# A change to a kernel

A Trainium2 kernel in raw Bass. Each change is traced through the code before it is run; then its result is given, and at the end why.

## The inputs

From the reference program:

~~~python
D_MODEL = 1024
BATCH = 1
SEQ = 512
DEPTH = 2
DEC_BATCH = 8
DEC_SEQ = 1
PAST_LEN = 2048
PAGE_SIZE = 128
PLE_DIM = 256
N_MIXERS = 2
N_A = (DEPTH + 1) // 2
N_B = DEPTH // 2
EPS = 1e-6
ML_HEADS = 4
ML_DV = D_MODEL // ML_HEADS
ML_DK = ML_DV // 2
ML_CHUNK = 64
ML_HK = ML_HEADS * ML_DK
ML_IN = 2 * ML_HK + 2 * D_MODEL + 2 * ML_HEADS
FORGET_BIAS = 3.0
SW_HEADS = 16
SW_KV_HEADS = 4
SW_HD = D_MODEL // SW_HEADS
SW_GROUP = SW_HEADS // SW_KV_HEADS
WINDOW = 128
SW_BLOCK = WINDOW
SW_IN = (SW_HEADS + 2 * SW_KV_HEADS) * SW_HD
ROPE_THETA = 10000.0
D_FF = 2816
CONV_W = 3
kernel_name = "hybrid_mlstm_swa_convffn_decode_step"
_drawn_inputs = setup_inputs
def setup_inputs(seed: int = 0) -> dict:
    key = jax.random.key(seed)
    ks = iter(jax.random.split(key, 32))
    def nrm(shape, scale=1.0):
        return jax.random.normal(next(ks), shape, jnp.float32) * scale
    nbuf = min(WINDOW, PAST_LEN)
    D = D_MODEL
    return {
        "x_prompt": nrm((BATCH, SEQ, D)),
        "x_sample": nrm((DEC_BATCH, DEC_SEQ, D)),
        "p_prompt": nrm((DEPTH, BATCH, SEQ, PLE_DIM)),
        "p_sample": nrm((DEPTH, DEC_BATCH, DEC_SEQ, PLE_DIM)),
        "state_mlstm_C": nrm((N_A, DEC_BATCH, ML_HEADS, ML_DK, ML_DV)),
        "state_mlstm_n": nrm((N_A, DEC_BATCH, ML_HEADS, ML_DK)),
        "state_mlstm_m": nrm((N_A, DEC_BATCH, ML_HEADS)),
        "cache_swa_k": nrm((N_B, DEC_BATCH, nbuf, SW_KV_HEADS, SW_HD)),
        "cache_swa_v": nrm((N_B, DEC_BATCH, nbuf, SW_KV_HEADS, SW_HD)),
        "state_conv": nrm((DEPTH, DEC_BATCH, CONV_W - 1, 2 * D_FF)),
        "g_pre_mix": 1.0 + nrm((DEPTH, D), 0.02),
        "g_post_mix": 1.0 + nrm((DEPTH, D), 0.02),
        "g_pre_ffn": 1.0 + nrm((DEPTH, D), 0.02),
        "g_post_ffn": 1.0 + nrm((DEPTH, D), 0.02),
        "g_ple": 1.0 + nrm((DEPTH, D), 0.02),
        "ml_w_in": nrm((N_A, D, ML_IN), D ** -0.5),
        "ml_b_gate": nrm((N_A, 2 * ML_HEADS), 0.1) + jnp.repeat(jnp.array([0.0, FORGET_BIAS], jnp.float32), ML_HEADS),
        "ml_w_out": nrm((N_A, D, D), D ** -0.5),
        "sw_w_in": nrm((N_B, D, SW_IN), D ** -0.5),
        "sw_sinks": nrm((N_B, SW_HEADS), 0.5),
        "sw_w_out": nrm((N_B, SW_HEADS * SW_HD, D), (SW_HEADS * SW_HD) ** -0.5),
        "ffn_w_up": nrm((DEPTH, D, 2 * D_FF), D ** -0.5),
        "ffn_conv_w": nrm((DEPTH, CONV_W, 2 * D_FF), CONV_W ** -0.5),
        "ffn_conv_b": nrm((DEPTH, 2 * D_FF), 0.02),
        "ffn_w_down": nrm((DEPTH, D_FF, D), D_FF ** -0.5),
        "ple_w_proj": nrm((DEPTH, PLE_DIM, D), PLE_DIM ** -0.5),
        "ple_w_gate": nrm((DEPTH, D, D), D ** -0.5),
    }
def setup_inputs(seed=0):
    import zlib
    import numpy as np
    out = dict(_drawn_inputs(seed))
    spreads = {}
    factors = {'g_post_ffn': 3.377, 'g_ple': 200.0, 'sw_sinks': 8.0}
    for name, (base, spread) in spreads.items():
        noise = np.random.default_rng([zlib.crc32(name.encode()), seed]).standard_normal(out[name].shape)
        drawn = base * np.exp(spread * noise) if base else spread * noise
        out[name] = __import__('jax').numpy.asarray(drawn.astype(out[name].dtype))
    for name, factor in factors.items():
        out[name] = (out[name] * factor).astype(out[name].dtype)
    return out
~~~

## The kernel

This version passes the check below. Parts that the changes do not touch are left out, as marked.

~~~python
from contextlib import ExitStack
import concourse.bass as bass
from concourse import mybir
F32 = mybir.dt.float32
F32R = mybir.dt.float32r
BF16 = mybir.dt.bfloat16
ALU = mybir.AluOpType
ACT = mybir.ActivationFunctionType
AXX = mybir.AxisListType.X
P = 128
D = 1024
KT = D // P
SEQ, DEC = 512, 8
T = SEQ + DEC
HT = T // 2
# ... lines 16 to 24 left out
PAST, WINDOW, THETA = 2048, 128, 10000.0
# ... lines 26 to 36 left out
SPLIT = 3
STAGES = [("kv", 12, KT), ("qo", 12, KT), ("mout", KT, KT),
          ("up0", UP, KT), ("down0", 2 * KT, DKH), ("pw0", 2, KT), ("ple0", KT, KT),
# ... lines 40 to 44 left out
CHUNK0, SLOT, USED, BEFORE = {}, {}, {}, {}
NRING, NEXTRA = 3, 5
SQA = 5
FIRST, BESIDE = 7, 5
# ... lines 49 to 54 stand in the diff
for _s in ORDER:
    CHUNK0[_s] = _c
    for _k in range(COUNT[_s]):
        if _s == "mout" and _k >= NRING:
# ... lines 59 to 61 left out
        elif _s[:2] == "up" and SPLIT <= _k < 2 * SPLIT:
            _slot = NRING + _k - SPLIT
# ... lines 64 to 71 left out
READ0, YREAD0, ACC0, SUM, MA0 = {}, {}, {}, {}, {}
_r = _y = _a = _n = _m = 0
for _s in ORDER:
    READ0[_s], YREAD0[_s], ACC0[_s], MA0[_s] = _r, _y, _a, _m
# ... lines 76 to 82 stand in the diff
        _m += SPLIT
    if _s == "qkv":
        _a += 1 + KT
    for _h in (0, 1) if _s in ("mout", "sout", "down0", "down1") else (0,) if _s == "qkv" else ():
        _n += 1
        SUM[_s, _h] = _n
XSET = {"kv": 0, "mout": KT, "up0": 2 * KT, "ple0": 4 * KT, "qkv": 6 * KT, "sout": 7 * KT, "up1": 7 * KT + 4 * NB + 1,
        "ple1": 9 * KT + 4 * NB + 1}
SQ0 = {"kv": 0, "up0": KT, "ple0": 3 * KT, "up1": 5 * KT, "ple1": 7 * KT}
# ... lines 92 to 94 left out
PREROOT = {(s, q): 2 * i + q + 1 for i, s in enumerate(("up0", "ple0", "up1", "ple1")) for q in range(2)}
GROUPED = {sq: n + 1 for n, sq in enumerate(sq for sq in PREROOT if sq[0][:2] != "up" or sq[1])}
POST = {"up0": "mout", "ple0": "down0", "up1": "sout", "ple1": "down1"}
# ... lines 98 to 114 left out
def build(nc, g):
    with ExitStack() as ctx:
# ... lines 117 to 152 left out
        cv = sb("cv", [P, T])
        rotated = at("rotated", [P, 2, T], sb.top)
        sq = sb("sq", [P, 2, T])
        acc = sb("acc", [P, T])
        rstd = sb("rstd", [P, T])
# ... lines 158 to 177 left out
        sg = [u[:, r, 2:2 + T] for r in range(2)] + [gate_more[:, r, :] for r in range(2)]
# ... lines 179 to 198 left out
        pwo = em("pwo", [P, KT, T])
# ... lines 200 to 278 left out
        sp = u[:, 0, 2:3 + WINDOW]
# ... lines 280 to 298 left out
        s_mm, s_read = sem("chunk_done"), sem("tile_read")
        s_eps, s_h = sem("eps_set"), sem("embedding_added")
        s_xh, s_xr, s_sq, s_squ = sem("x_high"), sem("x_ready"), sem("squared"), sem("squares_summed")
        s_acc, s_ss, s_root, s_rootp = sem("acc_done"), sem("sum_ready"), sem("root_ready"), sem("pre_root_ready")
        s_yr, s_dve, s_act = sem("y_read"), sem("dve_step"), sem("act_step")
        s_ma, s_pw, s_pwr = sem("first_half_done"), sem("p_product"), sem("p_product_read")
# ... lines 305 to 311 left out
        s_sig, s_side = sem("sigmoid_done"), sem("side_read")
        s_psq = sem("ple_square")
        s_out, s_ystored = sem("stored"), sem("y_stored")
# ... lines 315 to 338 left out
        s_spn, s_spt, s_sptr, s_spv, s_satt = (sem("sample_soft"), sem("sample_turned"), sem("sample_turn_read"),
                                              sem("sample_pv"), sem("sample_att"))
        s_rotl = sem("last_rotated")
        s_spz, s_spw, s_sprow = sem("sample_soft_zero"), sem("sample_pv_rows"), sem("sample_pv_rows_read")
# ... lines 343 to 349 stand in the diff
        def ahead(stage, k):
            while k >= COUNT[stage]:
                stage, k = ORDER[ORDER.index(stage) + 1], k - COUNT[stage]
            return stage, k
        def depth(c):
            return next(DEPTHK[s] for s in reversed(ORDER) if CHUNK0[s] <= c)
        def halves(ap):
            return ap.rearrange("p (q t) -> p q t", q=2)
        def bank(stage, c):
            if stage[:2] == "up":
                return side if c == 2 else tile[c % 2 if c < SPLIT else (c + 1) % 2]
            if stage[:4] == "down":
                return tile[(c + 1) % 2]
            if stage[:3] == "ple":
                return side if c == 2 else tile[(c + 1) % 2 if c < SPLIT else c % 2]
            if stage == "kv":
                return (tile[0], tile[1], side, sums)[c] if c < SPLIT + 1 else tile[c % 2]
            if stage == "qkv" and c == 0:
                return side
            return tile[c % 2]
# ... lines 370 to 408 left out
        HALF = KT // 2 * P
        first_weights, front_in = [g.weights["kv"][c, :, 0:HALF] for c in range(2)], g.front
        @block.sync
        def _(sp):
            sp.dma_start(h[:, 0, :], g.x[:, 0, :]).then_inc(s_x, 16)
            sp.dma_start(h[:, 1, :], g.x[:, 1, :]).then_inc(s_x_tile[0], 16)
            for k in range(2, 4):
                sp.dma_start(h[:, k, :], g.x[:, k, :]).then_inc(s_x_tile[k - 1], 16)
            for c in range(2):
                sp.dma_start(raw[c][:, HALF:2 * HALF], g.weights["kv"][c, :, HALF:2 * HALF]).then_inc(s_raw[c], 16)
            sp.dma_start(h[:, 4:6, :], g.x[:, 4:6, :]).then_inc(s_x_mid, 16)
            sp.dma_start(h[:, 6:KT, :], g.x[:, 6:KT, :]).then_inc(s_x_rest, 16)
            def load(stage, k):
                c = CHUNK0[stage] + k
                if BEFORE[c] is not None:
                    sp.wait_ge(s_mm, BEFORE[c] + 1)
                if stage == "mout" and k == NRING:
                    sp.wait_ge(s_st_t, 1)
                if stage == "mout" and k == NRING + 1:
                    for b in range(2):
                        sp.wait_ge(s_cst[b], 16 * DEC // 2)
                if stage == "mout" and k == NRING + 2:
                    sp.wait_ge(s_num, NB * NH)
                if stage == "mout" and k == NRING + 3:
                    sp.wait_ge(s_cps, 16)
                if stage == "mout" and k == NRING + 4:
                    sp.wait_ge(s_afin, NH + 1)
                    sp.wait_ge(s_out, 16 * 5)
                if stage[:3] == "ple" and k == 1:
                    sp.wait_ge(s_mm, CHUNK0["pw" + stage[3]])
                if stage == "sout" and k == NRING:
                    sp.wait_ge(s_pv, 4 * NB)
                    sp.wait_ge(s_out, 16 * STORED_L0)
                if stage == "sout" and k == KT - 1:
                    sp.wait_ge(s_spw, 1)
                sp.dma_start(raw[SLOT[c]][:, 0:DEPTHK[stage] * P], g.weights[stage][k]).then_inc(s_raw[SLOT[c]], 16)
            for stage in ORDER:
                for k in range(2 if stage == "kv" else 0, COUNT[stage]):
                    load(stage, k)
                    if stage == "kv" and k == 2:
                        sp.dma_start(const[:, 0:C_CAUSAL], g.const[:, 0:C_CAUSAL]).then_inc(s_const, 16)
                        sp.dma_start(const[:, C_CAUSAL:], g.const[:, C_CAUSAL:]).then_inc(s_const_rest, 16)
# ... lines 451 to 460 stand in the diff
            made = Chain(pool, s_made)
            pool.wait_ge(s_const_rest, 16)
            made.did(nc.gpsimd.memset(bandB[:], 0.0))
# ... lines 464 to 476 left out
            made.link(nc.gpsimd.tensor_tensor(partsB[:, 0, :], partsB[:, 0, :], partsB[:, 1, :], ALU.add))
            for e, column in enumerate((bandB[:, :, 0, 0, 0], bandB[:, :, 1, 1, HD])):
                made.did(nc.gpsimd.tensor_tensor(column, partsB[:, 0, :], partsB[:, 2, :], ALU.add))
            pool.wait_ge(s_mm, CHUNK0["qkv"] + 2)
# ... lines 481 to 488 left out
        def last_rotation(pool):
            pool.wait_ge(s_mm, CHUNK0["qkv"] + COUNT["qkv"])
            clear_between(soft_late)
            pool.wait_ge(s_read, READ0["qkv"] + LASTQ + 1)
# ... lines 493 to 520 left out
        def _(pool):
# ... lines 522 to 525 left out
            nc.gpsimd.memset(cv[0:32, :], 0.0).then_inc(s_rows0, 1)
# ... lines 527 to 533 left out
            for b in range(2):
                pool.wait_ge(s_mm, 3 + b)
                pool.dma_start(cring[:, b], g.c_in[b]).then_inc(s_cin[b], 16)
            pool.wait_ge(s_mm, 5)
            pool.dma_start(convw[:], g.convw[0]).then_inc(s_cw, 16)
            pool.dma_start(prev[:], g.conv_prev[0]).then_inc(s_cw, 16)
# ... lines 540 to 552 left out
            pool.wait_ge(s_vturn, 1)
            for a in range(4):
                pool.dma_start(g.v_rows.rearrange("b (i a f) -> b i a f", a=4, f=32)[:, :, a, :],
                               vturn[32 * a + 32 - DEC:32 * a + 32]).then_inc(s_vst, 16)
# ... lines 557 to 569 stand in the diff
                if b < NH:
                    pool.wait_ge(s_wcol, 1)
                    pool.wait_ge(s_turned, 1)
                    scale_keys(nc.gpsimd, b)
# ... lines 574 to 587 left out
            pool.dma_start(g.n_s, nst[:]).then_inc(s_out, 16)
            pool.dma_start(g.m_all, mout[:]).then_inc(s_out, 16)
# ... lines 590 to 602 left out
            pool.wait_ge(s_out, 16 * stored)
            pool.wait_ge(s_cps, 16)
            for layer in range(NL):
                up, down, ple = f"up{layer}", f"down{layer}", f"ple{layer}"
                if layer:
                    pool.wait_ge(s_hid, FT)
                    pool.wait_ge(s_out, 16 * stored)
                    pool.dma_start(convw[:], g.convw[layer]).then_inc(s_cw, 16)
# ... lines 611 to 616 stand in the diff
                pool.dma_start(pin[:], g.p[layer]).then_inc(s_p, 16)
                if layer == 0:
                    pool.wait_ge(s_mm, CHUNK0["ple0"] + 1 + NEXTRA)
# ... lines 620 to 624 left out
                    pool.dma_start(g.k_p, qk[:, 0:2, SEQ - WINDOW:SEQ]).then_inc(s_out, 16)
                    pool.dma_start(g.v_p, vs[:, :, SEQ - WINDOW:SEQ]).then_inc(s_out, 16)
                    pool.dma_start(g.k_s, kc[:, :, :, 1:WINDOW + 1]).then_inc(s_out, 16)
                    pool.wait_ge(s_vtr, 3)
                    pool.dma_start(g.v_s[WINDOW - 1], vnew[:]).then_inc(s_out, 16)
                    last_rotation(pool)
                    pool.wait_ge(s_ss, SUM["qkv", 0])
                    nc.gpsimd.memset(acc[:], 0.0).then_inc(s_acc, 1)
# ... lines 633 to 636 left out
            pool.wait_ge(s_out, 16 * stored)
        @block.scalar
        def _(act):
            chain = Chain(act, s_act)
            def high(stage, k):
                c = CHUNK0[stage] + k
                j, n = SLOT[c], depth(c) * P
                act.wait_ge(s_raw[j], 16 * USED[c])
                nc.scalar.activation(wH[j][:, 0:n], raw[j][:, 0:n], ACT.Copy).then_inc(s_high, 1)
# ... lines 646 to 656 left out
            def group_sums(stage, q):
                act.wait_ge(s_psum, GROUPED[stage, q])
                nc.scalar.activation(square(stage, q, 0), sums[:, q, 0:HT], ACT.Copy).then_inc(s_psumr, 1)
            def inputs(stage, k, q, layer, norm):
# ... lines 661 to 663 left out
                nc.scalar.activation(square(stage, q, k), h[:, k, tokens(q)], ACT.Square).then_inc(s_sq, 1)
            def y_unit(stage, y, c, q):
                if stage[:4] == "down":
                    if q == 0:
                        act.wait_ge(s_ma, MA0[stage] + 1)
                    else:
                        act.wait_ge(s_mm, CHUNK0[stage] + COUNT[stage])
                    src, k, acc0 = bank(stage, c)[:, q, 0:HT], c, ACC0[stage] + 1
                else:
                    if q == 0:
                        act.wait_ge(s_ma, MA0[stage] + c + 1)
                    else:
                        act.wait_ge(s_mm, CHUNK0[stage] + c + 1)
                    src, k, acc0 = unit_bank(stage, c, q), c, ACC0[stage] + 1 + KT * q
                nc.scalar.activation(y[:, k, tokens(q)], src, ACT.Copy)
                if k >= 2:
                    act.wait_ge(s_acc, acc0 + k - 1)
                nc.scalar.activation(sq[:, k % 2, tokens(q)], src, ACT.Square).then_inc(s_yr, 1)
            def first_high(c, half):
                act.wait_ge(s_raw[c] if half else s_raw0[c], 16)
                part = slice(half * HALF, (half + 1) * HALF)
                nc.scalar.activation(wH[c][:, part], raw[c][:, part], ACT.Copy).then_inc(s_high if half else s_high0, 1)
# ... lines 686 to 709 left out
            nc.scalar.activation(gpart[:], sums[:, 0, 0:HT], ACT.Copy).then_inc(s_gpart, 1)
# ... lines 711 to 755 left out
            def sigmoids(k0, k1):
                act.wait_ge(s_read, READ0["qo"] + NH + k1)
                nc.scalar.activation(kvq[:, NH + k0:NH + k1, :], kvq[:, NH + k0:NH + k1, :], ACT.Sigmoid).then_inc(s_sigo, 1)
# ... lines 759 to 782 left out
            def feed_forward(layer, mixer, y, beside):
                up, down, pw, ple = f"up{layer}", f"down{layer}", f"pw{layer}", f"ple{layer}"
                if layer:
                    act.wait_ge(s_out, 16 * STORED_L0)
# ... lines 787 to 823 left out
                def hid_high(p):
                    act.wait_ge(s_gated, FT * layer + p + 1)
                    nc.scalar.activation(touch[:], eps[:], ACT.Copy)
                    nc.scalar.activation(hidH[:, p, :], cv[:], ACT.Copy).then_inc(s_hh, 1)
                for c in range(UP):
# ... lines 829 to 838 left out
                    act.wait_ge(s_read, READ0[up] + c + 1)
# ... lines 840 to 842 left out
                for c in range(COUNT[down] - 2):
# ... lines 844 to 847 left out
                    if c % 2:
                        k = c // 2
                        act.wait_ge(s_mm, CHUNK0[down] + c + 1)
                        src = bank(down, k)[:, :, 0:HT]
                        nc.scalar.activation(halves(y_down[:, k, :]), src, ACT.Copy)
                        if k >= 2:
                            act.wait_ge(s_acc, ACC0[down] + k)
                        nc.scalar.activation(halves(sq[:, k % 2, :]), src, ACT.Square).then_inc(s_yr, 1)
                high(pw, 0)
                load_sqrt()
                def p_copy(j):
                    for q in range(2):
                        if j % 4 == 3 and q == 1:
                            act.wait_ge(s_mm, CHUNK0[pw] + j // 4 + 1)
                        else:
                            act.wait_ge(s_pw, 2 * (KT - 1) * layer + 2 * j + q + 1 - j // 4)
                        nc.scalar.activation(pwo[:, j, tokens(q)], p_bank(j)[:, q, 0:HT], ACT.Copy).then_inc(s_pwr, 1)
                def ple_input(k, q):
                    inputs(ple, k, q, layer, G_PLE)
                y_unit(down, y_down, KT - 1, 0)
                root(down, 0, cg)
                for k in range(3):
                    ple_input(k, 0)
                high(pw, 1)
                y_unit(down, y_down, KT - 1, 1)
                ple_input(3, 0)
                p_copy(0)
                root(down, 1, cg)
# ... lines 876 to 879 left out
                ple_input(6, 0)
                p_copy(3)
                ple_input(7, 0)
# ... lines 883 to 898 stand in the diff
                group_sums(ple, 1)
                high(ple, 4)
                pre_root(ple, 1)
                for c in range(5, KT):
                    high(ple, c)
                def sigmoid(c):
# ... lines 905 to 913 stand in the diff
                        nc.scalar.activation(pxH[:, c, :], h[:, c, :], ACT.Copy,
                                             scale=gains[:, layer + 1, G_PRE_MIX, c:c + 1]).then_inc(s_xh, 1)
                        if c >= 2:
                            act.wait_ge(s_acc, ACC0["qkv"] + c)
                        nc.scalar.activation(sq[:, c % 2, :], h[:, c, :], ACT.Square).then_inc(s_psq, 1)
# ... lines 919 to 922 left out
                for c in range(2, 6):
                    sigmoid(c + 1)
                    next_high(c)
                    if c == 3 and layer + 1 < NL:
                        high("qkv", 0)
                next_high(6)
                if layer + 1 < NL:
                    high("qkv", 1)
# ... lines 931 to 936 left out
            def rotate(t):
                act.wait_ge(s_read, READ0["qkv"] + t + 1)
# ... lines 939 to 1010 left out
        def _(pe):
# ... lines 1012 to 1027 left out
            def chunk(stage, k0, x, fresh=False, between=lambda k: None):
# ... lines 1029 to 1037 left out
                mm.then_inc(s_mm, 1)
            def free_after(stage, k0):
                r = READ0[stage]
                if stage == "kv":
                    if k0 == SPLIT:
                        pe.wait_ge(s_gread, 1)
                    else:
                        pe.wait_ge(s_read, r + (k0 - 3 if k0 < SPLIT + 3 else k0 - 1))
                elif stage[:2] == "up" or stage[:3] == "ple":
                    pe.wait_ge(s_read, r + (k0 - 2 if k0 < SPLIT + 2 else k0 - 1))
                elif r + k0 >= 2:
                    pe.wait_ge(s_read, r + k0 - 1)
            def square_group(stage, q, part):
                pe.wait_ge(s_sq, SQ0[stage] + KT * q + 4 * part + 4)
                if part == 0:
                    pe.wait_ge(s_root, ROOT[POST[stage], q])
                for j in range(4):
                    mm = nc.tensor.matmul(sums[32 * j:32 * j + 32, q, 0:HT], ones[:, 0:32], square(stage, q, 4 * part + j),
                                          start=(part == 0), stop=(part == 1), skip_group_check=True)
                if part:
                    mm.then_inc(s_psum, 1)
            def square_sum(stage, q):
                if (stage, q) in GROUPED:
                    pe.wait_ge(s_psumr, GROUPED[stage, q])
                else:
                    pe.wait_ge(s_root, ROOT[POST[stage], q])
# ... lines 1064 to 1071 stand in the diff
                    if stage[:4] == "down":
                        pe.wait_ge(s_rootp, PREROOT["up" + stage[4], 1])
                mm = nc.tensor.matmul(sums[:, q, 0:HT], ones, acc[:, tokens(q)], start=True, stop=whole)
                if whole:
                    mm.then_inc(s_ss, 1)
                    return
                pe.wait_ge(s_yr, YREAD0[stage] + (KT * (q + 1) if stage[:4] != "down" else KT + q))
                nc.tensor.matmul(sums[:, q, 0:HT], ones, sq[:, (KT - 1) % 2, tokens(q)], start=False, stop=True
                                 ).then_inc(s_ss, 1)
            X = (xH, xL)
            def gate_parts(k):
                for q in range(2):
                    j = 2 * (k % 2) + q
                    mm = nc.tensor.matmul(sums[32 * j:32 * j + 32, 0, 0:HT], wg[:, k, :], h[:, k, tokens(q)],
# ... lines 1086 to 1117 left out
            def first_chunk(c, k0, k1):
# ... lines 1119 to 1122 left out
                if k1 == KT:
                    mm.then_inc(s_mm, 1)
# ... lines 1125 to 1177 left out
            def scores(n):
                if n == 0:
                    pe.wait_ge(s_read, READ0["mout"] - 1)
# ... lines 1181 to 1187 left out
            def outer(n, j0, j1):
                if n == 0 and j0 == 0:
                    pe.wait_ge(s_read, READ0["mout"])
# ... lines 1191 to 1240 left out
            def first_units(stage):
                for k0, k1 in ((0, 4), (4, 6), (6, KT)):
                    for c in range(2):
# ... lines 1244 to 1249 left out
                        if k1 == KT:
                            mm.then_inc(s_ma, 1)
            def mixer_units(stage, q, between):
                for k0 in range(KT):
# ... lines 1254 to 1260 left out
                    if n >= 4:
                        pe.wait_ge(s_yr, YREAD0[stage] + n - 3)
# ... lines 1263 to 1276 left out
                    mm.then_inc(s_mm if q else s_ma, 1)
                    if q == 0:
                        between(k0)
            def first_half(stage, c, freed, between=lambda k: None):
# ... lines 1281 to 1288 left out
                mm.then_inc(s_ma, 1)
            def second_half(stage, c, k0, k1):
# ... lines 1291 to 1295 left out
                if k1 == KT:
                    mm.then_inc(s_mm, 1)
            def last_chunk(stage):
                c = CHUNK0[stage] + KT - 1
                weights_ready(c)
                for q in range(2):
                    for k in range(KT):
                        mm = half_product(c, k, X, k, q, bank(stage, KT - 1)[:, q, 0:HT], k == 0, k == KT - 1)
                    mm.then_inc(s_mm if q else s_ma, 1)
            def feed_forward(layer, mixer, beside):
                up, down, pw, ple = f"up{layer}", f"down{layer}", f"pw{layer}", f"ple{layer}"
# ... lines 1307 to 1331 left out
                for k0 in range(KT - 1):
                    for part in range(2):
                        c = d0 + 2 * k0 + part
                        if k0 == 0:
                            pe.wait_ge(s_hid, FT * layer + (part + 1) * DKH)
                        weights_ready(c)
                        if part == 0:
                            if k0 < 2:
                                pe.wait_ge(s_read, READ0[up] + UP - 1 + k0)
                            else:
                                pe.wait_ge(s_yr, YREAD0[down] + k0 - 1)
                        for k in range(DKH):
                            mm = product(c, k, hid, part * DKH + k, bank(down, k0), k == 0 and part == 0,
                                         k == DKH - 1 and part == 1)
                        mm.then_inc(s_mm, 1)
                pe.wait_ge(s_yr, YREAD0[down] + KT - 2)
                for q in range(2):
                    out = bank(down, KT - 1)[:, q, 0:HT]
                    for part in range(2):
                        c = d0 + 2 * (KT - 1) + part
                        if q == 0:
                            weights_ready(c)
# ... lines 1354 to 1360 stand in the diff
                    if q == 0:
                        mm.then_inc(s_ma, 1)
                pe.wait_ge(s_pr, layer + 1)
                for j in range(KT):
                    c, jj = CHUNK0[pw] + j // 4, j % 4
                    if jj == 0:
                        weights_ready(c)
                    for q in range(2):
                        if j >= 2:
                            pe.wait_ge(s_pwr, 2 * KT * layer + 2 * (j - 2) + q + 1)
                        for k in range(EKT):
                            mm = half_product(c, EKT * jj + k, (pH, pL), k, q, p_bank(j)[:, q, 0:HT], k == 0, k == EKT - 1)
                        mm.then_inc(s_mm if jj == 3 and q == 1 else s_pw, 1)
                    if j == 0:
                        y_sum(down, 1)
# ... lines 1376 to 1400 left out
            def turn_values():
                pe.wait_ge(s_read, READ0["qkv"] + 2)
                pe.wait_ge(s_side, KT)
# ... lines 1404 to 1411 left out
            def window_scores(gi):
                gp, n = divmod(gi, 4)
                if gi < BESIDE:
                    pe.wait_ge(s_read, READ0["qkv"] + FIRST + gi)
# ... lines 1416 to 1418 left out
                if gi == BESIDE + 1:
                    pe.wait_ge(s_read, READ0["qkv"] + LASTQ + 1)
# ... lines 1421 to 1518 left out
            def first_chunks():
                def tiles(c, k0, k1):
# ... lines 1521 to 1523 left out
                    if k1 == KT:
                        mm.then_inc(s_mm, 1)
# ... lines 1526 to 1531 left out
                pe.wait_ge(s_acc, ACC0["qkv"] + KT + 1)
# ... lines 1533 to 1586 left out
        def _(dve):
            chain = Chain(dve, s_dve)
            def low(stage, k):
                c = CHUNK0[stage] + k
                j, n = SLOT[c], depth(c) * P
                dve.wait_ge(s_high, c + 1)
                nc.vector.tensor_tensor(wL[j][:, 0:n], raw[j][:, 0:n], wH[j][:, 0:n].bitcast(F32),
                                        ALU.subtract).then_inc(s_low, 1)
# ... lines 1595 to 1600 left out
            def fold_squares(stage, q):
# ... lines 1602 to 1605 left out
                nc.vector.tensor_tensor(tiles[:, 0, :], tiles[:, 0, :], tiles[:, 1, :], ALU.add).then_inc(s_fold, 1)
# ... lines 1607 to 1612 left out
            def residual(post, pre, y, layer, g_post, g_pre):
                def step(k, q):
                    n = ADD0[post] + KT * q
                    if k < KT:
                        if n + k >= 2:
                            dve.wait_ge(s_added, n + k - 1)
                        nc.vector.scalar_tensor_tensor(
                            out=update(k), in0=y[:, k, tokens(q)], scalar=gains[:, layer, g_post, k:k + 1],
                            in1=cg[:, tokens(q)], op0=ALU.mult, op1=ALU.mult).then_inc(s_update, 1)
# ... lines 1622 to 1628 left out
            def scaled_read(stage, c, dst, rows=P, scale=1.0):
                dve.wait_ge(s_mm, CHUNK0[stage] + c + 1)
                nc.vector.scalar_tensor_tensor(out=halves(dst), in0=bank(stage, c)[0:rows, :, 0:HT], scalar=scale,
                                               in1=halves(rstd[0:rows, :]), op0=ALU.mult, op1=ALU.mult
                                               ).then_inc(s_read, 1)
                dve.wait_ge(s_read, READ0[stage] + c + 1)
            def first_read(stage, c, dst):
                dve.wait_ge(s_ma, MA0[stage] + c + 1)
                nc.vector.tensor_tensor(dst[:, tokens(0)], bank(stage, c)[:, 0, 0:HT], rstd[:, tokens(0)], ALU.mult)
            def second_read(stage, c, dst):
                dve.wait_ge(s_mm, CHUNK0[stage] + c + 1)
                nc.vector.tensor_tensor(dst[:, tokens(1)], bank(stage, c)[:, 1, 0:HT], rstd[:, tokens(1)], ALU.mult
                                        ).then_inc(s_read, 1)
                dve.wait_ge(s_read, READ0[stage] + c + 1)
            def add_unit(stage, c, q):
                dve.wait_ge(s_yr, YREAD0[stage] + KT * q + c + 1)
                dve.wait_ge(s_acc, ACC0[stage] + 1 + KT * q + c)
                nc.vector.tensor_tensor(acc[:, tokens(q)], acc[:, tokens(q)], sq[:, c % 2, tokens(q)], ALU.add
                                        ).then_inc(s_acc, 1)
            def clear_acc():
                nc.vector.memset(acc[:], 0.0).then_inc(s_acc, 1)
            def first_low(c, half):
                dve.wait_ge(s_high if half else s_high0, c + 1)
                part = slice(half * HALF, (half + 1) * HALF)
# ... lines 1653 to 1676 left out
            nc.vector.tensor_tensor(squares[:, 0, :], squares[:, 0, :], squares[:, 1, :], ALU.add).then_inc(s_sqadd, 1)
# ... lines 1678 to 1911 left out
            def feed_forward(layer, mixer, y, beside):
                up, down, pw, ple = f"up{layer}", f"down{layer}", f"pw{layer}", f"ple{layer}"
# ... lines 1914 to 1963 left out
                def conv(c):
# ... lines 1965 to 1969 left out
                    nc.vector.scalar_tensor_tensor(out=dst[:, 0:SEQ], in0=ur[:, 1:SEQ + 1], scalar=taps[:, r, 1:2],
                                                   in1=dst[:, 0:SEQ], op0=ALU.mult, op1=ALU.add).then_inc(s_c1, 1)
# ... lines 1972 to 1974 left out
                    nc.vector.scalar_tensor_tensor(out=dst[:, 0:SEQ], in0=ur[:, 0:SEQ], scalar=taps[:, r, 0:1],
                                                   in1=dst[:, 0:SEQ], op0=ALU.mult, op1=ALU.add).then_inc(s_cc, 1)
                    if r:
                        dve.wait_ge(s_silu, FT * layer + c // 2 + 1)
                        dve.wait_ge(s_cc, UP * layer + c + 1)
                        nc.vector.tensor_tensor(cv[:], cg[:], cv[:], ALU.mult).then_inc(s_gated, 1)
# ... lines 1981 to 1984 left out
                for c in range(UP):
                    read_up(c)
                    if c == 0:
                        low(up, 4)
                        low(up, 5)
                    if c > SPLIT:
                        low(*ahead(up, c + 2))
# ... lines 1992 to 1994 left out
                for c in range(COUNT[down] - 2):
                    low(down, c + 2)
# ... lines 1997 to 1999 left out
                    if c % 2:
                        k = c // 2
                        dve.wait_ge(s_yr, YREAD0[down] + k + 1)
# ... lines 2003 to 2008 stand in the diff
                    step(k, 0)
                    if k == 6:
                        low(pw, 1)
# ... lines 2012 to 2019 stand in the diff
                for c in range(2):
                    first_read(ple, c, sg[c])
                low(ple, 3)
# ... lines 2023 to 2025 left out
                low(ple, 4)
                gate_read(2)
                low(ple, 5)
# ... lines 2029 to 2031 left out
                def embed_square(c):
                    dve.wait_ge(s_psq, c + 1)
                    dve.wait_ge(s_acc, ACC0["qkv"] + c + 1)
                    nc.vector.tensor_tensor(acc[:], acc[:], sq[:, c % 2, :], ALU.add).then_inc(s_acc, 1)
                def gated_sum(c):
                    if c:
                        dve.wait_ge(s_h, KT * layer + c)
                    dve.wait_ge(s_sig, KT * layer + c + 1)
                    dve.wait_ge(s_pwr, 2 * KT * layer + 2 * c + 2)
                    nc.vector.tensor_tensor(cv[:], sg[c % 4], pwo[:, c, :], ALU.mult).then_inc(s_side, 1)
                    dve.wait_ge(s_side, KT * layer + c + 1)
                    nc.vector.tensor_tensor(h[:, c, :], h[:, c, :], cv[:], ALU.add).then_inc(s_h, 1)
                    if not last:
                        if c:
                            embed_square(c - 1)
                        dve.wait_ge(s_xh, XSET["qkv"] + c + 1)
                        nc.vector.scalar_tensor_tensor(out=pxL[:, c, :], in0=h[:, c, :],
                                                       scalar=gains[:, layer + 1, G_PRE_MIX, c:c + 1],
                                                       in1=pxH[:, c, :].bitcast(F32), op0=ALU.mult, op1=ALU.subtract
# ... lines 2051 to 2070 stand in the diff
                gated_sum(2)
                low(ple, 6)
                gate_read(4)
                gated_sum(3)
                low(ple, 7)
                gate_read(5)
                gated_sum(4)
                if not last:
                    low("qkv", 0)
# ... lines 2080 to 2084 left out
                else:
                    gate_read(7)
                    low("qkv", 1)
# ... lines 2088 to 2092 left out
            def rope_products(t):
# ... lines 2094 to 2100 left out
                nc.vector.tensor_tensor(cv[:], rotated[:, t % 2, :], sin_t[:], ALU.mult).then_inc(s_rotr, 1)
# ... lines 2102 to 2123 left out
            def sample_queries(G):
                if G == 0:
# ... lines 2126 to 2128 left out
                    nc.vector.tensor_copy(kc[:, :, :, WINDOW], qk[:, 0:2, SEQ:T].rearrange("p g b -> p b g")).then_inc(s_qp, 1)
# ... lines 2130 to 2146 left out
            def sample_normalise():
# ... lines 2148 to 2150 left out
                nc.vector.tensor_scalar(sp, sp, sst[:, 6:7], None, ALU.mult).then_inc(s_spn, 1)
                dve.wait_ge(s_spn, 1)
                nc.vector.tensor_scalar(spd, ident, sp[:, WINDOW:WINDOW + 1], None, ALU.mult).then_inc(s_spn, 1)
# ... lines 2154 to 2300 left out
def kernel(**inputs):
# ... lines 2302 to 2312 left out
    qo = seq(0, NH) + seq(2 * hk + D, KT)
# ... lines 2314 to 2324 left out
    for layer in range(NL):
# ... lines 2326 to 2392 left out
    return tuple(np.ascontiguousarray(x) for x in outputs)
~~~

## The check

Each version is built for the chip and then run in the instruction-level simulator with its race detector on. The run must end, and the outputs must be finite and agree with the reference within bounds. A version can fail by a data race, a semaphore race, a deadlock, NaN or inf, wrong values, a read of memory that it has not written, or a refusal by the build. The simulator fills memory that was never written with NaN and refuses most reads of bytes that still belong to an earlier tile.

## Change 1, to the kernel above

~~~diff
--- before.py
+++ after.py
@@ -49,6 +49,8 @@
 LASTQ = COUNT["qkv"] - 1
 MADE = 17
 BOTH = 6
+COPIES = tuple((r, min(r + 32, WINDOW - 1)) for r in range(0, WINDOW, 32))
+PIECES = (slice(0, HT), slice(HT, HT + HT // 2), slice(HT + HT // 2, T))
 QUERIED = 6
 MOUT_EXTRA = (1, 2, 0, 3, 4)
 _ring, _c, _last, _uses = 0, 0, {}, {}
@@ -76,7 +78,7 @@
     if _s in ("mout", "sout"):
         _y, _a, _m = _y + 2 * KT, _a + 2 * KT, _m + KT
     elif _s[:4] == "down":
-        _y, _a, _m = _y + KT + 1, _a + KT, _m + 1
+        _y, _a, _m = _y + KT + 1, _a + KT + 1, _m + 1
     elif _s[:2] != "pw":
         _r += COUNT[_s]
     if _s[:2] == "up" or _s[:3] == "ple":
@@ -343,7 +345,7 @@
         s_z, s_soft, s_norm, s_tu, s_tua, s_tud, s_pv = (
             sem("shift_ready"), sem("soft_exp"), sem("soft_ready"), sem("soft_turned"),
             sem("soft_read_act"), sem("soft_read_dve"), sem("pv_done"))
-        STORED_L0 = 10
+        STORED_L0 = 12
         block = ctx.enter_context(nc.Block())
         def tokens(q):
             return slice(q * HT, (q + 1) * HT)
@@ -451,10 +453,10 @@
             for k0, k1 in ((0, 4), (4, 6), (6, 7)):
                 sp.wait_ge(s_h, KT + k1)
                 sp.dma_start(g.y[:, k0:k1, :], h[:, k0:k1, :]).then_inc(s_ystored, 16)
-            for q in range(2):
-                sp.wait_ge(s_h, 2 * KT + q)
-                sp.dma_start(g.y[:, KT - 1, tokens(q)], h[:, KT - 1, tokens(q)]).then_inc(s_ystored, 16)
-            sp.wait_ge(s_ystored, 16 * 5)
+            for i, piece in enumerate(PIECES):
+                sp.wait_ge(s_h, 2 * KT + i)
+                sp.dma_start(g.y[:, KT - 1, piece], h[:, KT - 1, piece]).then_inc(s_ystored, 16)
+            sp.wait_ge(s_ystored, 16 * 6)
         def update(k):
             return cv[:, k % 2 * HT:(k % 2 + 1) * HT]
         def band_and_sinks(pool):
@@ -557,13 +559,7 @@
             pool.wait_ge(s_vst, 16 * 4)
             for a in range(4):
                 pool.dma_start(vrows[32 * a:32 * a + DEC, :], g.v_rows).then_inc(s_vrow, 16)
-            pool.wait_ge(s_mm, CHUNK0["qo"])
-            pool.dma_start(g.conv_old, g.conv_prev[:, :, :, 1, :]).then_inc(s_out, 16)
-            for i in range(2):
-                pool.wait_ge(s_mm, CHUNK0["qo"] + 1 + i)
-                r0, r1 = i * WINDOW // 2, (i + 1) * WINDOW // 2 - i
-                pool.dma_start(g.v_s[r0:r1], g.vc_in[r0 + 1:r1 + 1]).then_inc(s_out, 16)
-            stored = 3
+            stored = 0
             for b in range(DEC):
                 pool.wait_ge(s_cnew, b + 1)
                 pool.dma_start(g.c_s[b], cring[:, b % 2]).then_inc(s_cst[b % 2], 16)
@@ -611,6 +607,13 @@
                     pool.dma_start(prev[:], g.conv_prev[layer]).then_inc(s_cw, 16)
                 pool.wait_ge(s_afin if layer == 0 else s_rope, NH + 1 if layer == 0 else 2 + KT)
                 nc.gpsimd.memset(u[:, :, 0:2], 0.0).then_inc(s_pad, 1)
+                if layer == 0:
+                    for i, (r0, r1) in enumerate(COPIES):
+                        pool.wait_ge(s_mm, CHUNK0["up0"] + 4 * i + 4)
+                        pool.dma_start(g.v_s[r0:r1], g.vc_in[r0 + 1:r1 + 1]).then_inc(s_out, 16)
+                    pool.wait_ge(s_mm, CHUNK0["up0"] + 4 * len(COPIES) + 4)
+                    pool.dma_start(g.conv_old, g.conv_prev[:, :, :, 1, :]).then_inc(s_out, 16)
+                    stored += len(COPIES) + 1
                 pool.wait_ge(s_hid, FT * (layer + 1))
                 pool.dma_start(g.newrows[layer], newrows[:]).then_inc(s_out, 16)
                 stored += 1
@@ -883,16 +886,16 @@
                 high(ple, 0)
                 p_copy(4)
                 p_copy(5)
+                high(ple, 1)
                 ple_input(0, 1)
                 group_sums(ple, 0)
-                high(ple, 1)
                 p_copy(6)
+                high(ple, 2)
                 ple_input(1, 1)
                 p_copy(7)
                 ple_input(2, 1)
                 pre_root(ple, 0)
                 ple_input(3, 1)
-                high(ple, 2)
                 for k in range(4, KT):
                     ple_input(k, 1)
                 high(ple, 3)
@@ -905,9 +908,9 @@
                     act.wait_ge(s_read, READ0[ple] + c + 1)
                     nc.scalar.activation(sg[c % 4], sg[c % 4], ACT.Sigmoid).then_inc(s_sig, 1)
                 def last_sigmoid():
-                    for q in range(2):
-                        act.wait_ge(s_read, READ0[ple] + KT + q)
-                        nc.scalar.activation(sg[3][:, tokens(q)], sg[3][:, tokens(q)], ACT.Sigmoid).then_inc(s_sig, 1)
+                    for i, piece in enumerate(PIECES):
+                        act.wait_ge(s_read, READ0[ple] + KT + i)
+                        nc.scalar.activation(sg[3][:, piece], sg[3][:, piece], ACT.Sigmoid).then_inc(s_sig, 1)
                 def next_high(c):
                     if layer + 1 < NL:
                         act.wait_ge(s_h, KT * layer + c + 1)
@@ -1064,8 +1067,8 @@
                     pe.wait_ge(s_fold, int(stage[2]) + 1)
                 nc.tensor.matmul(sums[:, q, 0:HT], ones, square(stage, q, 0), start=True, stop=True).then_inc(s_squ, 1)
             def y_sum(stage, q):
-                whole = stage[:4] != "down" and q == 0
-                n = KT - 1 if stage[:4] == "down" else 2 * KT - 1 if q else KT
+                whole = q == 0
+                n = KT if q == 0 or stage[:4] == "down" else 2 * KT - 1
                 pe.wait_ge(s_acc, ACC0[stage] + 1 + n)
                 if q == 0:
                     pe.wait_ge(s_root, ROOT[stage, 0] - 1)
@@ -1354,7 +1357,7 @@
                         for k in range(DKH):
                             mm = half_product(c, k, hid, part * DKH + k, q, out, k == 0 and part == 0,
                                               k == DKH - 1 and part == 1)
-                            if q == 1 and part == 0 and k == 3:
+                            if q == 1 and part == 0 and k == 4:
                                 y_sum(down, 0)
                         if q == 1:
                             mm.then_inc(s_mm, 1)
@@ -2003,6 +2006,10 @@
                         dve.wait_ge(s_acc, ACC0[down] + k + 1)
                         nc.vector.tensor_tensor(acc[:], acc[:], sq[:, k % 2, :], ALU.add).then_inc(s_acc, 1)
                 low(pw, 0)
+                dve.wait_ge(s_yr, YREAD0[down] + KT)
+                dve.wait_ge(s_acc, ACC0[down] + KT)
+                nc.vector.tensor_tensor(acc[:, tokens(0)], acc[:, tokens(0)], sq[:, (KT - 1) % 2, tokens(0)], ALU.add
+                                        ).then_inc(s_acc, 1)
                 step = residual(down, ple, y_down, layer, G_POST_FFN, G_PLE)
                 one_over(down, 0, cg[:, tokens(0)])
                 for k in range(KT + 2):
@@ -2012,8 +2019,8 @@
                 one_over(down, 1, cg[:, tokens(1)])
                 for k in range(KT + 2):
                     step(k, 1)
-                    if k in (1, 3, 5):
-                        low(ple, k // 2)
+                    if k in (1, 3, 4):
+                        low(ple, {1: 0, 3: 1, 4: 2}[k])
                 def gate_read(c):
                     (scaled_read if c > 1 else second_read)(ple, c, sg[c % 4])
                 pre_one_over(ple, 0)
@@ -2051,20 +2058,33 @@
                                                        ).then_inc(s_xr, 1)
                 def last_chunk():
                     n, c = KT * (layer + 1), KT - 1
+                    def read(i):
+                        piece, q = PIECES[i], int(i > 0)
+                        from0 = slice(piece.start - HT * q, piece.stop - HT * q)
+                        if i == 0:
+                            dve.wait_ge(s_ma, MA0[ple] + SPLIT + 1)
+                        if i == 1:
+                            dve.wait_ge(s_mm, CHUNK0[ple] + KT)
+                        nc.vector.tensor_tensor(sg[3][:, piece], bank(ple, c)[:, q, from0], rstd[:, piece], ALU.mult
+                                                ).then_inc(s_read, 1)
+                    def gate(i):
+                        piece = PIECES[i]
+                        dve.wait_ge(s_sig, n + i)
+                        nc.vector.tensor_tensor(cv[:, piece], sg[3][:, piece], pwo[:, c, piece], ALU.mult).then_inc(s_side, 1)
+                    def add(i):
+                        piece = PIECES[i]
+                        dve.wait_ge(s_side, n + i)
+                        nc.vector.tensor_tensor(h[:, c, piece], h[:, c, piece], cv[:, piece], ALU.add).then_inc(s_h, 1)
                     dve.wait_ge(s_h, n - 1)
-                    for q in range(2):
-                        if q == 0:
-                            dve.wait_ge(s_ma, MA0[ple] + SPLIT + 1)
-                        else:
-                            dve.wait_ge(s_mm, CHUNK0[ple] + KT)
-                        nc.vector.tensor_tensor(sg[3][:, tokens(q)], bank(ple, c)[:, q, 0:HT], rstd[:, tokens(q)], ALU.mult
-                                                ).then_inc(s_read, 1)
-                        dve.wait_ge(s_sig, n + q)
-                        nc.vector.tensor_tensor(cv[:, tokens(q)], sg[3][:, tokens(q)], pwo[:, c, tokens(q)], ALU.mult
-                                                ).then_inc(s_side, 1)
-                        dve.wait_ge(s_side, n + q)
-                        nc.vector.tensor_tensor(h[:, c, tokens(q)], h[:, c, tokens(q)], cv[:, tokens(q)], ALU.add
-                                                ).then_inc(s_h, 1)
+                    read(0)
+                    gate(0)
+                    add(0)
+                    read(1)
+                    read(2)
+                    gate(1)
+                    gate(2)
+                    add(1)
+                    add(2)
                 gated_sum(0)
                 gated_sum(1)
                 gate_read(3)
~~~

### Trace

1. The hunks in order.
 - Module top: adds `COPIES` and `PIECES`, slices over `WINDOW` and `T`.
 - Counts: `_a` grows by KT + 1 per down stage, moving every later `ACC0`.
 - `STORED_L0`: 10 to 12, compared with `s_out`.
 - Sync tail: three piece stores of `h[:, KT-1]` to `g.y`; `s_ystored` ends at 16 * 6.
 - Pool prologue: the `conv_old` store and two `v_s` stores on `s_out` go; `stored = 0`.
 - Pool layer 0: four `v_s` copies and `conv_old` after the memset of `u`, gated on `s_mm`.
 - Scalar: `high(ple, 1)` and `high(ple, 2)` move earlier; `last_sigmoid` runs three pieces.
 - Tensor: `y_sum` makes q = 0 whole for down too; its place moves from k == 3 to k == 4.
 - Vector: one more half add into `acc`; `low(ple, 2)` moves from step 5 to step 4; `last_chunk` is split by `PIECES`.

2. `COPIES` with WINDOW = 128 gives (0,32), (32,64), (64,96), (96,127). Rows 0 to 126 of `v_s` come from rows 1 to 127 of `vc_in`, the same union as the removed pair (0,64), (64,127). Row 127 is still written by `g.v_s[WINDOW - 1]`. `PIECES` is 0:260, 260:390, 390:520, which covers T = 520.

3. Does the new `s_acc` count agree? For a down stage the clear gives ACC0+1, and the full adds k = 0 to 6 give ACC0+2 to ACC0+8. The new half add waits `ACC0[down] + KT` = ACC0+8 and gives ACC0+9. `_a + KT + 1` reserves 9. `y_sum(down, 0)` has n = 8 and waits ACC0+1+8 = ACC0+9. `y_sum(down, 1)` also has n = KT and passes on the same value. For mout and sout, q = 0 has n = 8 and q = 1 has n = 15, as before. The counts agree.

4. Can that half add block the tensor queue at k == 4? It needs `s_yr` at YREAD0+8: seven full units plus `y_unit(down, y_down, KT - 1, 0)`. That unit waits `s_ma` at MA0+1, which the q == 0 half raises before the q == 1 half starts. Its square waits `acc0 + k - 1` = ACC0+7, reached by the add of k = 5. `low(pw, 0)` ahead of the half add needs `high(pw, 0)`, which the scalar queue runs before the unit. Nothing in that chain needs the matmuls after k == 4. The half add writes `acc[:, tokens(0)]` and reads `sq[:, 1, tokens(0)]`; the concurrent `y_unit` for q = 1 writes `sq[:, 1, tokens(1)]`, disjoint. It closes.

5. The pieces of `last_chunk`, with n = KT*(layer+1). Reads raise `s_read` to READ0[ple]+8, +9, +10; sigmoid i waits `READ0[ple] + KT + i`. Gate i waits `s_sig` at n + i: 7 earlier sigmoids in the layer leave n - 1, so piece 0 gives n, piece 1 n + 1, piece 2 n + 2. `s_side` and `s_h` follow the same numbers; sync waits 2*KT + i with n = 16. `from0` is 0:130 and 130:260 of the q = 1 half for pieces 1 and 2. `read(2)` needs no wait of its own, since `read(1)` on the same queue already waited `s_mm` for the chunk. Six y stores (three early, three pieces) match 16 * 6.

6. `high(ple, 1)` now precedes `ple_input(0, 1)` and `high(ple, 2)` follows `p_copy(6)`. `high` waits `s_raw`; the load of ple k = 1 waits `s_mm` at `CHUNK0["pw" + stage[3]]`, which is reached when the stages before pw are finished. No tensor work that depends on the moved scalar instructions stands before that value. On Vector, `low(ple, 2)` at step 4 waits `s_high`; pieces of the residual chain between it and the scalar queue are partly left out, so that one point stays open.

7. Now the moved stores and `s_out`. Who waits on `s_out`? `STORED_L0`, the Pool waits on `16 * stored`, and, in the sync loads, which no hunk touches:
 `if stage == "mout" and k == NRING + 4:` then `sp.wait_ge(s_out, 16 * 5)`.
 NRING = 3, so k = 7, the last mout chunk (COUNT is KT = 8). The wait is met on every run that loads this chunk.

8. What did the 5 count? Formerly three: `conv_old` and two `v_s` copies, then `n_s` and `m_all`, which makes 5 stores of 16. The former total supports that nothing else stood there: 3 + 2 + 1 (`newrows`) + 4 (`k_p`, `v_p`, `k_s`, `v_s[WINDOW - 1]`) = 10 = old `STORED_L0`. The new total is 2 + 5 + 1 + 4 = 12. The `c_s` stores go to `s_cst`, not `s_out`. So ahead of the layer loop `s_out` now ends at 16 * 2 = 32, while sync needs 80.

9. Can the other three arrive in time? The next increments are the layer-0 copies, and the first is behind `pool.wait_ge(s_mm, CHUNK0["up0"] + 4 * i + 4)` with i = 0. To bring `s_out` to 80, three of those must complete, i = 0, 1, 2, so `s_mm` must reach CHUNK0["up0"] + 12.

10. Can `s_mm` get there without the held load? The sync queue runs `for stage in ORDER:` with loads in sequence. The wait for mout k = 7 stands before that chunk's `dma_start` and before every up0 load. `STAGES` lists mout before up0. The tensor engine's last mout chunk needs its raw data on `s_raw`, converted by `high` and `low`, before it can raise `s_mm`. So `s_mm` cannot pass CHUNK0["up0"] - 1, and even the first copy never issues. The cycle is: sync waits `s_out`, Pool waits `s_mm`, tensor waits weights, weights wait sync.

11. Could `s_out` be raised by another engine? The printed stores with `.then_inc(s_out, 16)` are all on Pool, and later ones follow this wait in Pool's queue. A left-out early store would break the total of 10, and with it the `stored` waits, as step 8 shows. The Trainium skill's hang page names an unsatisfiable set of semaphore waits as a usual cause of a kernel hang, which is this case.

12. Weighing: the arithmetic of `acc`, the pieces and the row copies closes; the reordering around `low(ple, 2)` is open but comes much later. The stale `16 * 5` is certain on every schedule and is met during mout, before any up0 matmul. The forecast is a deadlock: sync at 80 while `s_out` stays at 32.

Verdict before the run: it deadlocks (chance of passing: 3 in 100).

### Result

The version deadlocked.

~~~text
DeadlockException: Deadlock detected!
simulate(): machine quiescent with 18 timeline(s) still parked — deadlock:
  core 0 I-1014: parked on SemWait { wait: SyncWait { sync_type: semaphore, id: 111, ant_name: Some("weights_in7"), wait_mode: sem_ge_imm, wait_value: Some(16), wait_reg: None }, receive_overhead_ns: 8 }
  core 0 I-14254: parked on SemWait { wait: SyncWait { sync_type: semaphore, id: 112, ant_name: Some("weights_high"), wait_mode: sem_ge_imm, wait_value: Some(32), wait_reg: None }, receive_overhead_ns: 7 }
[cut]
~~~

## Trying a fix

Steps 7 to 10 found it. `weights_in7` at 16 is the withheld mout k = 7 in slot NRING + 4; `weights_high` at 32 is `low`'s wait for chunk 12 + 12 + 8. The repair must count only `n_s` and `m_all`. The message is cut.

~~~diff
--- before.py
+++ after.py
@@ -436,5 +436,5 @@
                 if stage == "mout" and k == NRING + 4:
                     sp.wait_ge(s_afin, NH + 1)
-                    sp.wait_ge(s_out, 16 * 5)
+                    sp.wait_ge(s_out, 16 * 2)
                 if stage[:3] == "ple" and k == 1:
                     sp.wait_ge(s_mm, CHUNK0["pw" + stage[3]])
~~~

The first two `s_out` increments are now `n_s` and `m_all`, so 32 is reachable. The copies issue after Pool's wait on `16 * stored`, likely 32, so their increments follow the counted ones. The moved copies touch DRAM only and need no hold on a weight slot. STORED_L0 at 12 still agrees. The open risk is a second fault behind the first: the moved `high` and `low` calls, or the removed Pool waits. Chance of passing: 85 in 100.

The patched version passed the check.

The run confirms that 32 is reachable, and the check found no second fault behind this one; the patched version was not run on a chip. The patch cures the fault and keeps the whole change. Issuing three of the moved stores early again would also end the cycle, but would take that part of the change back. The removed Pool waits and the moved `high` and `low` calls were not tested alone.

## Why change 1 failed

The rule is from the code: a wait must be reachable by increments that do not themselves depend on that wait. Before the change, the three moved stores were gated no later than `CHUNK0["qo"] + 2`, a count reached without the last mout chunk, so all five counted stores could finish. A chip would hang too, since the program's own semaphore counts form the cycle.

The trace in hindsight. The forecast was right, by the real cause; steps 7 to 10 decided it. The totals 10 and 12 in step 8 recount correctly. Step 6 left the place of `low(ple, 2)` open because lines are left out; the patched version keeps that move and passes, so under the simulator it does not block. Steps 8 and 11 leaned on a total for left-out stores; the patched count of 2 agrees with it. That `n_s` and `m_all` are the first two stores on `s_out`, and that the held load needs no other store, still rests on left-out lines and on the passing run. The `s_acc` and piece counts of steps 3 to 5 also stand in the patched version.

To carry over. When stores that raise a shared counting semaphore move to a later point, recount every absolute wait on that semaphore, including those on other engines and outside the diff, and check that the increments needed to reach each count do not themselves depend on that wait. A moved increment may come after a wait that does not need it, as in the patched version.
